# A change to a kernel

A Trainium2 kernel in raw Bass. Each change is traced through the code before it is run; then its result is given, and at the end why.

## The inputs

From the reference program:

~~~python
D_MODEL = 2048
BATCH = 1
SEQ = 512
DEPTH = 1
MLA_V_DIM = 128
MLA_HEADS = (D_MODEL // 2) // MLA_V_DIM
MLA_NOPE_DIM = 128
MLA_ROPE_DIM = 64
MLA_QK_DIM = MLA_NOPE_DIM + MLA_ROPE_DIM
Q_LORA_RANK = 512
KV_LORA_RANK = 512
ROPE_THETA = 10000.0
SWA_HEAD_DIM = 64
SWA_HEADS = (D_MODEL // 2) // SWA_HEAD_DIM
SWA_KV_HEADS = 2
SWA_GROUP = SWA_HEADS // SWA_KV_HEADS
WINDOW = 128
NUM_BUCKETS = 32
MAX_DISTANCE = 128
Q_BLOCK = 128
MIX_WIDTH = MLA_HEADS * MLA_V_DIM + SWA_HEADS * SWA_HEAD_DIM
D_FF = ((-(-8 * D_MODEL // 3)) + 255) // 256 * 256
IN_SIZES = (Q_LORA_RANK, KV_LORA_RANK, MLA_ROPE_DIM,
            SWA_HEADS * SWA_HEAD_DIM, SWA_KV_HEADS * SWA_HEAD_DIM, SWA_KV_HEADS * SWA_HEAD_DIM)
IN_WIDTH = sum(IN_SIZES)
RMS_EPS = 1e-6
NEG_INF = -1e30
kernel_name = "hymba_mla_swa_sink_t5_sandwich"
_drawn_inputs = setup_inputs
def setup_inputs(seed: int = 0) -> dict:
    key = jax.random.key(seed)
    ks = jax.random.split(key, 20)
    f32 = jnp.float32
    def w(k, shape, fan_in):
        return jax.random.normal(k, shape, f32) * fan_in ** -0.5
    def gain(k, shape):
        return 1.0 + 0.05 * jax.random.normal(k, shape, f32)
    x = jax.random.normal(ks[0], (BATCH, SEQ, D_MODEL), f32)
    positions = jnp.broadcast_to(jnp.arange(SEQ, dtype=jnp.int32)[None, :], (BATCH, SEQ))
    return {
        "x": x,
        "positions": positions,
        "g_mix_pre": gain(ks[1], (DEPTH, D_MODEL)),
        "w_in": w(ks[2], (DEPTH, D_MODEL, IN_WIDTH), D_MODEL),
        "g_cq": gain(ks[3], (DEPTH, Q_LORA_RANK)),
        "g_ckv": gain(ks[4], (DEPTH, KV_LORA_RANK)),
        "w_uq": w(ks[5], (DEPTH, Q_LORA_RANK, MLA_HEADS * MLA_QK_DIM), Q_LORA_RANK),
        "w_ukv": w(ks[6], (DEPTH, KV_LORA_RANK, MLA_HEADS * (MLA_NOPE_DIM + MLA_V_DIM)), KV_LORA_RANK),
        "sinks": 0.5 * jax.random.normal(ks[7], (DEPTH, SWA_HEADS), f32),
        "rel_bias": 0.5 * jax.random.normal(ks[8], (NUM_BUCKETS, SWA_HEADS), f32),
        "w_o": w(ks[9], (DEPTH, MIX_WIDTH, D_MODEL), MIX_WIDTH),
        "g_mix_post": gain(ks[10], (DEPTH, D_MODEL)),
        "g_ffn_pre": gain(ks[11], (DEPTH, D_MODEL)),
        "w_gate": w(ks[12], (DEPTH, D_MODEL, D_FF), D_MODEL),
        "w_up": w(ks[13], (DEPTH, D_MODEL, D_FF), D_MODEL),
        "w_down": w(ks[14], (DEPTH, D_FF, D_MODEL), D_FF),
        "g_ffn_post": gain(ks[15], (DEPTH, D_MODEL)),
    }
def setup_inputs(seed=0):
    import zlib
    import numpy as np
    out = dict(_drawn_inputs(seed))
    spreads = {}
    factors = {'sinks': 8.0}
    for name, (base, spread) in spreads.items():
        noise = np.random.default_rng([zlib.crc32(name.encode()), seed]).standard_normal(out[name].shape)
        drawn = base * np.exp(spread * noise) if base else spread * noise
        out[name] = __import__('jax').numpy.asarray(drawn.astype(out[name].dtype))
    for name, factor in factors.items():
        out[name] = (out[name] * factor).astype(out[name].dtype)
    return out
~~~

## The kernel

This version passes the check below. Parts that the changes do not touch are left out, as marked.

~~~python
import math
from contextlib import ExitStack
import numpy as np
import concourse.bass as bass
from concourse import mybir
F32 = mybir.dt.float32
F32R = mybir.dt.float32r
I32 = mybir.dt.int32
ALU = mybir.AluOpType
ACT = mybir.ActivationFunctionType
AX = mybir.AxisListType
P = 128
D = 2048
S = 512
DFF = 5632
TB = S // P
KD = D // P
LORA = 512
KL = LORA // P
# ... lines 20 to 24 left out
SWA_DIM = 64
WINDOW = 128
NUM_BUCKETS = 32
# ... lines 28 to 31 left out
MLA_SCALE = 1.0 / math.sqrt(NOPE + ROPE)
SWA_SCALE = 1.0 / math.sqrt(SWA_DIM)
C_Q, C_KV, C_KR, C_SQ = 0, 512, 1024, 1088
C_SK = C_SQ + SWA_HEADS * SWA_DIM
C_SV = C_SK + 128
IN_PANELS = ([("ckv", j, C_KV + P * j) for j in range(KL)] + [("cq", j, C_Q + P * j) for j in range(KL)]
             + [("kr", 0, C_KR), ("sk", 0, C_SK), ("sv", 0, C_SV)]
             + [("sq", j, C_SQ + P * j) for j in range(8)])
N_IN = len(IN_PANELS)
PAIRS = MLA_HEADS // 2
Q_MLA = N_IN
Q_OUT = Q_MLA + 2 * PAIRS
Q_FFN = Q_OUT + 16
BLOCKS = DFF // 512
PER_BLOCK = 12
# ... lines 47 to 53 stand in the diff
MAGIC = 12582912.0
def two_pi_pieces():
    point = 120
    rest = (31415926535897932384626433832795028841971 << point) // (5 * 10 ** 39)
    out = []
    for _ in range(4):
        shift = rest.bit_length() - 12
# ... lines 61 to 63 left out
def bucket_rows():
    dist = 255 - np.arange(BIAS_W)
# ... lines 66 to 71 left out
    rows = np.zeros((NUM_BUCKETS + 1, BIAS_W), np.float32)
    rows[bucket[valid], np.arange(BIAS_W)[valid]] = 1.0
# ... lines 74 to 79 left out
def build(nc, x, positions, g_mix_pre, w_in, g_cq, g_ckv, w_uq, w_ukv, sinks, rel_bias, w_o,
          g_mix_post, g_ffn_pre, w_gate, w_up, w_down, g_ffn_post, buckets, inv_freq, out):
    ctx = ExitStack()
    with ctx:
        base = nc.sbuf_base + 31 & ~31
        def sb(name, kb, shape, dt=F32):
            return nc.alloc_sbuf_tensor_at(name, shape, dt, offset=base + int(kb * 1024))
        def sem(name):
            return ctx.enter_context(nc.semaphore(name))
        assert nc.sbuf_top - base >= 207 * 1024
        raw = [sb(f"raw{i}", 8 * i, [P, 2048]) for i in range(2)]
        whi = [sb(f"whi{i}", 16 + 8 * i, [P, 2048], F32R) for i in range(2)]
        wlo = [sb(f"wlo{i}", 32 + 8 * i, [P, 2048], F32R) for i in range(2)]
        ident = sb("ident", 48, [P, P])
# ... lines 94 to 96 left out
        cos_t = sb("cos_t", 50, [P, S])
# ... lines 98 to 112 left out
        act_hi0 = sb("act_hi0", 54, [P, KD, S], F32R)
        act_lo0 = sb("act_lo0", 86, [P, KD, S], F32R)
# ... lines 115 to 122 left out
        ang, kk, kh = (sb(n, 164 + 2 * i, [P, S]) for i, n in enumerate(("ang", "kk", "kh")))
        w_ms, w_y, w_a = (sb(n, 170 + 2 * i, [P, S]) for i, n in enumerate(("w_ms", "w_y", "w_a")))
        rcol0 = sb("rcol0", 176, [P, TB, P])
        rrow0 = sb("rrow0", 160, [P, S])
        ckv = [sb("ckv_hi", 118, [P, KL, S], F32R), sb("ckv_lo", 126, [P, KL, S], F32R)]
        cq = [sb("cq_hi", 134, [P, KL, S], F32R), sb("cq_lo", 142, [P, KL, S], F32R)]
        craw = [sb("craw_kv", 150, [P, KL, S]), sb("craw_q", 162, [P, KL, S])]
        skd = sb("skd", 150, [P, 2, S])
        svt = sb("svt", 154, [P, S])
        kraw = sb("kraw", 158, [P, S])
        sqt = sb("sqt", 176, [P, S])
        sq_sum = sb("sq_sum", 204, [P, S])
# ... lines 135 to 153 stand in the diff
        mpt = [[sb("mpt0_hi", 150, [P, PT_W], F32R), sb("mpt0_lo", 155.5, [P, PT_W], F32R)],
               [sb("mpt1_hi", 186, [P, PT_W], F32R), sb("mpt1_lo", 191.5, [P, PT_W], F32R)]]
        kr = [sb("kr_hi", 162, [P, S], F32R), sb("kr_lo", 164, [P, S], F32R)]
        mp = [sb(f"mp{b}", 170 + 8 * b, [P, TB, S]) for b in range(2)]
        mixt = [[sb(f"mixt{kg}_hi", kb, [P, 4, S], F32R), sb(f"mixt{kg}_lo", kb + 8, [P, 4, S], F32R)]
                for kg, kb in enumerate((150, 166, 134, 118))]
        mixn = sb("mixn", 54, [P, TB, D])
# ... lines 161 to 163 left out
        act_hi = sb("act_hi", 118, [P, KD, S], F32R)
        act_lo = sb("act_lo", 150, [P, KD, S], F32R)
# ... lines 166 to 173 left out
        bank = [t[:, :] for t in pt_]
        bias_row = nc.dram_tensor("bias_row", (16, BIAS_W), F32, kind="Internal").ap()
        bias_all = nc.dram_tensor("bias_all", (P, 16 * BIAS_W), F32, kind="Internal").ap()
# ... lines 177 to 185 left out
        rows_out = sem("rows_out")
        pos_in = sem("pos_in")
        band_in = [sem(f"band_in{b}") for b in range(2)]
# ... lines 189 to 200 left out
        sines = sem("sines")
        act_h = sem("act_h")
        q_hi = sem("q_hi")
        s_exp = sem("s_exp")
        s_hi = sem("s_hi")
        s_out = sem("s_out")
# ... lines 207 to 213 left out
        lo_ready = sem("lo_ready")
        link_s = sem("link_s")
        brow_ready = sem("brow_ready")
        gain_cols = sem("gain_cols")
# ... lines 218 to 222 left out
        taken = sem("taken")
        normed = sem("normed")
        q_lo = sem("q_lo")
        s_max = sem("s_max")
        s_sink = sem("s_sink")
# ... lines 228 to 240 left out
        gained = sem("gained")
        g_done = sem("g_done")
        g_lo = sem("g_lo")
        y_ready = sem("y_ready")
        bias_mm = sem("bias_mm")
        gains_mm = sem("gains_mm")
        tr = sem("tr")
# ... lines 248 to 253 stand in the diff
        s_pv = sem("s_pv")
        m_proj = sem("m_proj")
        r_perm = sem("r_perm")
        m_qk = sem("m_qk")
        m_t = sem("m_t")
        m_pv = sem("m_pv")
        o_bank = sem("o_bank")
# ... lines 261 to 273 left out
        def k16(t):
            return t[:, :].rearrange("p (k n) -> p k n", k=KD)
        def k4(t, n=512):
            return t[:, 0:4 * n].rearrange("p (k n) -> p k n", k=4)
        def split_parts(q, slot):
# ... lines 279 to 282 left out
            for c0, w, a in ((0, NOPE, 0), (NOPE, ROPE, 2 * NOPE)):
                hi, lo = (k4(t, 384)[:, :, a:a + 2 * w].rearrange("p k (h n) -> p k h n", h=2)
# ... lines 285 to 302 left out
        UNITS = 16
        def split_hi(q, slot):
            nc.scalar.wait_ge(raw_in[slot], (q - slot) * 8 + 16)
            if not isinstance(q, int) or q >= 2:
                nc.scalar.wait_ge(used, q - 1)
            for dst, src, _ in split_parts(q, slot):
                last = nc.scalar.activation(dst, src, ACT.Copy)
            last.then_inc(hi_ready, 1)
        def split_lo(q, slot):
            nc.vector.wait_ge(hi_ready, q + 1)
            for hi, src, dst in split_parts(q, slot):
                last = nc.vector.tensor_tensor(dst, src, f(hi), ALU.subtract)
            last.then_inc(lo_ready, 1)
        def stat(u, kind):
            return st[:, u % 4, kind, :]
        MAXI, NEGM, SINKN, SINKE, TOTAL, RECI = range(6)
        def unit(u):
            return u // 4, u // 8, u % 4, (P if u % 4 == 0 else 0)
        def halves(u):
            first = 2 * u - (u + 3) // 4
            return [(kb, first + m) for m, kb in enumerate((1,) if u % 4 == 0 else (0, 1))]
        N_HALVES = halves(UNITS - 1)[-1][1] + 1
        def half_bank(h):
            return bank[4 + h % 3]
        def value_bank(h):
            return bank[3 if h % 2 and h < MLA_HEADS - 1 else 7]
# ... lines 329 to 335 stand in the diff
            return nc.vector.scalar_tensor_tensor(out=x1[:, t, a], in0=src[:, t, a], scalar=rstd[:, t:t + 1],
                                                  in1=x1[:, t, a], op0=ALU.mult, op1=ALU.add)
        def residual_times(src, t, a):
            return nc.scalar.activation(src[:, t, a], src[:, t, a], ACT.Copy, scale=rstd[:, t:t + 1])
        def residual_plus(src, t, a):
            return nc.gpsimd.tensor_tensor(x1[:, t, a], x1[:, t, a], src[:, t, a], ALU.add)
        NORM_GROUPS = ((0, 2), (2, 3), (3, 4))
# ... lines 343 to 353 left out
        def three(out_ap, a, b, first, last):
            nc.tensor.matmul(out_ap, a[0], b[0], start=first, stop=False)
            nc.tensor.matmul(out_ap, a[0], b[1], start=False, stop=False)
            return nc.tensor.matmul(out_ap, a[1], b[0], start=False, stop=last)
        block = ctx.enter_context(nc.Block())
        @block.sync
        def _(sp_):
            def fetch(q, src, view):
                if q >= 2:
                    sp_.wait_ge(lo_ready, q - 1)
# ... lines 364 to 382 left out
            def fetch_block(b):
                for j in range(PER_BLOCK):
                    slot = (Q_FFN + j) % 2
                    sp_.wait_ge(lo_ready, b * PER_BLOCK + (Q_FFN + j - 1))
                    if j < 8:
                        src = (wg_v, wu_v)[j % 2][:, :, bass.ds(b * 512 + P * (j // 2), P)]
                        sp_.dma_start(k16(raw[slot]), src).then_inc(raw_in[slot], 16)
# ... lines 390 to 395 left out
            sp_.wait_ge(lo_ready, Q_END - 1)
# ... lines 397 to 405 left out
        def _(pool):
# ... lines 407 to 434 left out
            for u in range(UNITS):
                lo = unit(u)[3]
                pool.wait_ge(s_reci, u + 1)
                blk = sp[u % 4][:, :, lo:256]
                nc.gpsimd.tensor_tensor(blk, blk, stat(u, RECI).unsqueeze(2).broadcast_to([P, 4, 256 - lo]),
                                        ALU.mult).then_inc(s_norm, 1)
            pool.wait_ge(s_out, UNITS)
            pool.wait_ge(used, N_IN)
            nc.gpsimd.memset(tri[:, :], 0.0).then_inc(made_m, 1)
# ... lines 444 to 449 left out
            pool.wait_ge(lo_ready, Q_FFN)
            hi, src, low = split_parts(Q_FFN, Q_FFN % 2)[0]
            nc.gpsimd.tensor_tensor(low, src, f(hi), ALU.subtract).then_inc(lo_ready, 1)
            pool.wait_ge(x_again, 16 * TB)
            for t in range(TB):
                for n in (2, 3):
                    pool.wait_ge(scaled, 2 * t + n - 1)
                    residual_plus(mixn, t, slice(512 * n, 512 * n + 512)).then_inc(x1_pool, 1)
# ... lines 458 to 464 left out
        def _(act):
            def copy_hi(dst, src, scale=None):
                if scale is None:
                    nc.scalar.activation(dst, src, ACT.Copy).then_inc(act_h, 1)
                else:
                    nc.scalar.activation(dst, src, ACT.Copy, scale=scale).then_inc(act_h, 1)
            def token_squares(src, junk):
                for t in range(TB):
                    if sumsqs[0]:
                        act.wait_ge(sumsq_x, sumsqs[0])
                    nc.scalar.activation(junk[:, :], src[:, t, :], ACT.Square,
                                         accum_out=ssum[:, t:t + 1]).then_inc(sumsq_x, 1)
# ... lines 477 to 485 left out
            for src in (g_ffn_pre, g_ckv, g_cq):
                rows = src[0].rearrange("(c p) -> c p", p=P)
                act.dma_start(gain_rows[at_row:at_row + rows.shape[0], :], rows).then_inc(rows_in, 16)
# ... lines 489 to 496 left out
            act.wait_ge(gain_cols, 1)
            for c in range(KD):
# ... lines 499 to 501 left out
                copy_hi(act_hi0[:, c, :], chunk_bank(c), gpre[:, c:c + 1])
# ... lines 503 to 507 left out
            split_hi(2, 0)
            act.wait_ge(brow_ready, 1)
            act.dma_start(bias_row, brow[:, :]).then_inc(row_out, 16)
            act.wait_ge(row_out, 16)
            act.dma_start(bias_all, bias_row.rearrange("h w -> (h w)").unsqueeze(0)
                          .broadcast_to([P, 16 * BIAS_W])).then_inc(rows_out, 16)
            act.dma_start(pos_i[:, :], positions.broadcast_to([P, S])).then_inc(pos_in, 16)
# ... lines 515 to 523 stand in the diff
                    n = q // KL
                    if j == 0 and n:
                        act.wait_ge(sumsq_c, n)
                    if j > 1:
                        act.wait_ge(sq_added, (KL - 1) * n + j - 1)
                    nc.scalar.activation((sqt if j else sq_sum)[:, :], craw[n][:, j, :],
                                         ACT.Square).then_inc(squares, 1)
                if q == 2:
                    act.wait_ge(angle_done, 1)
                    nc.scalar.activation(sin_t[:, :], ang[:, :], ACT.Sin).then_inc(sines, 1)
                    nc.scalar.activation(kk[:, :], ang[:, :], ACT.Sin, scale=0.5).then_inc(sines, 1)
                if q in (KL, 2 * KL):
# ... lines 536 to 538 left out
                    for i in range(KL):
                        act.wait_ge(normed, KL * n + i + 1)
                        copy_hi((ckv, cq)[n][0][:, i, :], craw[n][:, i, :])
                if what == "sk":
                    act.wait_ge(made, 11)
                    act.wait_ge(taken, q + 1)
                    for i in range(4):
                        g, e = i // 2, i % 2
                        rows = slice(64 * e, 64 * e + 64)
                        copy_hi(kpad[0][rows, g, e, :], skd[rows, g, :])
                if q == N_IN - 4:
                    act.wait_ge(taken, N_IN - 6)
                    split_queries_hi(0, 0)
                    split_queries_hi(0, 1)
                if q == N_IN - 8:
# ... lines 554 to 597 stand in the diff
                act.wait_ge(waited, value)
                copy_hi(dst, b)
            def exponentials(h):
                act.wait_ge(m_neg, h + 1)
                for i in range(TB):
                    blk = mp[h % 2][:, i, 0:P * (i + 1)]
                    nc.scalar.activation(blk, blk, ACT.Exp, bias=stat(h, NEGM)[:, i:i + 1],
                                         scale=MLA_SCALE, accum_out=stat(h, TOTAL)[:, i:i + 1]
                                         ).then_inc(m_exp, 1)
            def transposed_hi(h):
                if h >= 2:
                    act.wait_ge(m_pv, h - 1)
                for i, (o, w) in enumerate(PT_PARTS):
                    act.wait_ge(m_t, 3 * h + i + 1)
                    nc.scalar.activation(mpt[h % 2][0][:, o:o + w], bank[4 + i][:, 0:w],
                                         ACT.Copy).then_inc(m_hi, 1)
            def head_out(h):
                act.wait_ge(m_pv, h + 1)
                nc.scalar.activation(mix_m[:, h, :], value_bank(h), ACT.Copy).then_inc(m_out, 1)
# ... lines 617 to 628 left out
            for p in range(PAIRS):
# ... lines 630 to 638 left out
                if p == PAIRS - 1:
                    act.wait_ge(s_out, UNITS)
# ... lines 641 to 659 left out
            for i in range(16):
                q = Q_OUT + i
                if i % 4 == 3:
                    for t in range(TB):
                        if t < TB - 1:
                            act.wait_ge(o_bank, 3 * (i // 4) + t + 1)
                        else:
                            act.wait_ge(used, q + 1)
                        if i > 3 or t:
                            act.wait_ge(o_sq, 4 * (i // 4) + t)
                        nc.scalar.activation(junk4[:, 0:512], bank[4 * (i // 4 % 2) + t], ACT.Square,
                                             accum_out=ss4[:, t, i // 4:i // 4 + 1]).then_inc(o_sq, 1)
                        if i == 15:
                            norm_root(t, 3)
                            for u in ((), (0,), (1,), (2, 3))[t]:
                                act.wait_ge(o_taken, O_BASE - TB + u + 1)
                                act.wait_ge(rstd_ready, 1 + max(0, u - 1))
                                for n in (2, 3):
                                    residual_times(mixn, u, slice(512 * n, 512 * n + 512)).then_inc(scaled, 1)
# ... lines 679 to 715 left out
            for i, (t, cb) in enumerate(FINISH):
# ... lines 717 to 720 left out
                nc.scalar.activation(junk6[:, :], acc[:, t, 512 * cb:512 * cb + 512], ACT.Square,
                                     accum_out=ss4[:, t, cb:cb + 1]).then_inc(o_sq, 1)
# ... lines 723 to 729 left out
        def _(dve):
            chain = [0]
            def link(ins):
                chain[0] += 1
                ins.then_inc(link_s, 1)
                dve.wait_ge(link_s, chain[0])
            def sub_lo(dst, src, hi):
                lows[0] += 1
                dve.wait_ge(act_h, lows[0])
                nc.vector.tensor_tensor(dst, src, f(hi), ALU.subtract).then_inc(act_l, 1)
# ... lines 740 to 752 left out
            nc.vector.tensor_copy(gpre, bank[7][:, 0:KD]).then_inc(gain_cols, 1)
            def norm_column(col, count):
                dve.wait_ge(sumsq_x, TB * count)
                nc.vector.tensor_scalar(mean, ssum, 1.0 / D, EPS, ALU.mult, ALU.add).then_inc(mean_done, 1)
# ... lines 757 to 773 left out
            nc.vector.tensor_copy(gains[:, KD:], bank[7][:, KD:N_GAIN]).then_inc(gain_cols, 1)
            dve.wait_ge(bias_mm, 1)
            nc.vector.tensor_scalar(brow[:, :], bank[6][0:16, 0:BIAS_W], 1.0 / SWA_SCALE, None,
                                    ALU.mult).then_inc(brow_ready, 1)
# ... lines 778 to 780 left out
            def turns():
                dve.wait_ge(pos_in, 16)
                link(nc.vector.tensor_copy(ang[:, :], pos_i[:, :]))
                link(nc.vector.tensor_scalar(ang[:, :], ang[:, :], invf, None, ALU.mult))
                link(nc.vector.tensor_scalar(kk[:, :], ang[:, :], 1.0 / TWO_PI, MAGIC, ALU.mult, ALU.add))
                link(nc.vector.tensor_scalar(kk[:, :], kk[:, :], MAGIC, None, ALU.subtract))
                link(nc.vector.tensor_scalar(kh[:, :], kk[:, :], 1.0 / 2048, MAGIC, ALU.mult, ALU.add))
                link(nc.vector.tensor_scalar(kh[:, :], kh[:, :], MAGIC, None, ALU.subtract))
                link(nc.vector.scalar_tensor_tensor(out=kk[:, :], in0=kh[:, :], scalar=-2048.0, in1=kk[:, :],
                                                    op0=ALU.mult, op1=ALU.add))
            def angles():
                for c in two_pi_pieces():
                    link(nc.vector.scalar_tensor_tensor(out=ang[:, :], in0=kh[:, :], scalar=-2048.0 * c,
                                                        in1=ang[:, :], op0=ALU.mult, op1=ALU.add))
                    link(nc.vector.scalar_tensor_tensor(out=ang[:, :], in0=kk[:, :], scalar=-c, in1=ang[:, :],
                                                        op0=ALU.mult, op1=ALU.add))
                nc.vector.tensor_scalar(ang[:, :], ang[:, :], 3.1415925, -3.1415925, ALU.min,
                                        ALU.max).then_inc(angle_done, 1)
            def latent_norm(n):
                dve.wait_ge(sumsq_c, n + 1)
                nc.vector.tensor_scalar(w_ms[:, :], bank[2 + n], 1.0 / LORA, EPS, ALU.mult,
                                        ALU.add).then_inc(mean_done, 1)
                dve.wait_ge(root_done, n + 2)
                link(inverse_root(w_ms[:, :], w_y[:, :], w_y[:, :], w_a[:, :], w_a[:, :], w_y[:, :]))
                for i in range(KL):
                    nc.vector.scalar_tensor_tensor(out=craw[n][:, i, :], in0=craw[n][:, i, :],
                                                   scalar=(gckv, gcq)[n][:, i:i + 1], in1=w_y[:, :],
                                                   op0=ALU.mult, op1=ALU.mult).then_inc(normed, 1)
                for i in range(KL):
                    sub_lo((ckv, cq)[n][1][:, i, :], craw[n][:, i, :], (ckv, cq)[n][0][:, i, :])
            def split_queries_lo(gh, half):
# ... lines 812 to 861 stand in the diff
                        dve.wait_ge(s_exp, u + 1)
                        link(nc.vector.tensor_tensor(stat(u, MAXI), stat(u, TOTAL), stat(u, SINKE), ALU.add))
                        nc.vector.reciprocal(stat(u, RECI), stat(u, MAXI)).then_inc(s_reci, 1)
                if s == UNITS:
                    reciprocals()
                if s < UNITS:
                    gh, _, n, lo = unit(s)
                    dve.wait_ge(s_qk, s + 1)
                    if n == 0:
                        dve.wait_ge(band_in[gh % 2], 16 * (gh // 2 + 1))
                    if s >= 4:
                        dve.wait_ge(s_t, halves(s - 4)[-1][1] + 1)
# ... lines 874 to 881 left out
                    heads = slice(4 * gh, 4 * gh + 4)
                    nc.vector.scalar_tensor_tensor(out=stat(s, NEGM), in0=stat(s, MAXI), scalar=-SWA_SCALE,
                                                   in1=sink_neg[:, heads], op0=ALU.mult,
                                                   op1=ALU.min).then_inc(s_max, 1)
                    dve.wait_ge(s_max, s + 1)
                    nc.vector.tensor_tensor(stat(s, SINKN), stat(s, NEGM), sink[:, heads],
                                            ALU.add).then_inc(s_sink, 1)
                if s >= 3:
                    u = s - 3
                    for kb, h in halves(u):
                        dve.wait_ge(s_hi, h + 1)
                        nc.vector.tensor_tensor(spt[u % 2][1][:, kb, :], half_bank(h),
# ... lines 894 to 899 stand in the diff
                link(nc.vector.tensor_tensor(t_b[:, :], bank[7], sin_t[:, :], ALU.mult))
                nc.vector.tensor_tensor(t_a[:, :], t_a[:, :], t_b[:, :], ALU.add).then_inc(r_done, 1)
            dve.wait_ge(s_pv, UNITS)
            rotate(kraw[:, :], 0)
            sub_lo(kr[1][:, :], t_a[:, :], kr[0][:, :])
            def maxima(h):
# ... lines 906 to 909 left out
                for i in range(TB):
                    w = P * (i + 1)
                    dve.wait_ge(m_qk, 4 * h + i + 1)
                    nc.vector.tensor_tensor_reduce(
                        mp[h % 2][:, i, 0:w], bank[i][:, 0:w], tri[:, 384 - P * i:512], 1.0, -3e38,
                        ALU.add, ALU.max, stat(h, MAXI)[:, i:i + 1]).then_inc(m_max, 1)
                dve.wait_ge(m_max, 4 * h + 4)
                nc.vector.tensor_scalar(stat(h, NEGM), stat(h, MAXI), -MLA_SCALE, None,
                                        ALU.mult).then_inc(m_neg, 1)
            def probabilities(h):
                dve.wait_ge(m_exp, 4 * h + 4)
                link(nc.vector.reciprocal(stat(h, RECI), stat(h, TOTAL)))
                for i in range(TB):
                    blk = mp[h % 2][:, i, 0:P * (i + 1)]
                    nc.vector.tensor_scalar(blk, blk, stat(h, RECI)[:, i:i + 1], None,
                                            ALU.mult).then_inc(m_norm, 1)
# ... lines 926 to 941 left out
            for p in range(PAIRS):
# ... lines 943 to 949 left out
                for hh in range(2):
                    rows, other = slice(64 * hh, 64 * hh + 64), slice(64 - 64 * hh, 128 - 64 * hh)
# ... lines 952 to 969 left out
            def group_rstd(t0, t1, n_squares, n_root, n_rstd, meanwhile):
# ... lines 971 to 973 left out
                nc.vector.tensor_scalar(mean[:, c], ssum[:, c], 1.0 / D, EPS, ALU.mult,
                                        ALU.add).then_inc(mean_done, 1)
# ... lines 976 to 983 left out
            for i in range(16):
# ... lines 985 to 988 left out
                if i % 4 == 3:
                    cb = i // 4
                    for t in range(TB):
                        def take(t):
                            nc.vector.tensor_tensor(mixn[:, t, 512 * cb:512 * cb + 512], bank[4 * (cb % 2) + t],
                                                    gpost[:, 512 * cb:512 * cb + 512], ALU.mult
                                                    ).then_inc(o_taken, 1)
# ... lines 996 to 1023 left out
            def feed(b, panels=PER_BLOCK):
                for j in range(panels):
# ... lines 1026 to 1040 left out
                    if j >= 8:
                        cb = j - 8
                        for t in range(TB):
                            if t < TB - 1:
                                dve.wait_ge(d_bank, b * 12 + (3 * cb + t + 1))
                            else:
                                dve.wait_ge(used, q + 1)
                            a = acc[:, t, 512 * cb:512 * cb + 512]
                            nc.vector.tensor_tensor(a, a, bank[(4, 0)[cb % 2] + t], ALU.add).then_inc(o_taken, 1)
# ... lines 1050 to 1055 left out
            def last_lo(cb):
                q = Q_END - 4 + cb
                dve.wait_ge(hi_ready, q + 1)
                hi, low = last_down(cb)
                nc.vector.tensor_tensor(low, k4(raw[q % 2]), f(hi), ALU.subtract).then_inc(lo_ready, 1)
            last_lo(2)
            for i, (t, cb) in enumerate(FINISH):
# ... lines 1063 to 1066 left out
                nc.vector.tensor_tensor(a, a, bank[(i + 4) % 8], ALU.add).then_inc(o_taken, 1)
                if t >= 2 and cb:
                    times_gain(t, cb - 1)
                if cb == 3:
# ... lines 1071 to 1075 left out
                    residual(acc, t, slice(shared(t).stop, D)).then_inc(y_ready, 1)
        @block.tensor
        def _(pe):
            pe.wait_ge(made, 7)
            pe.wait_ge(gpre_in, 16)
            nc.tensor.transpose(bank[7][:, 0:KD], gpre_rows[:, :], ident[0:KD, 0:KD]).then_inc(gains_mm, 1)
            def transposed_and_multiplied(src, before, wait_src, w_panel, operand):
                hi, lo = k16(whi[w_panel % 2]), k16(wlo[w_panel % 2])
# ... lines 1084 to 1093 left out
                for k in range(KD):
                    if k + AHEAD < KD:
                        transpose_chunk(k + AHEAD)
                    if k == 0:
                        pe.wait_ge(lo_ready, w_panel + 1)
# ... lines 1099 to 1101 left out
                last.then_inc(used, 1)
            def norm_row(col, count):
                pe.wait_ge(rcol_ready, count)
                for t in range(TB):
                    last = nc.tensor.transpose(bank[7][:, P * t:P * t + P], col[:, t, :], ident[:, :])
                last.then_inc(rrow_mm, 1)
# ... lines 1108 to 1110 left out
            transposed_and_multiplied(xin, 0, x_ready, 0, (act_hi0, act_lo0))
            pe.wait_ge(gain_cols, 1)
            pe.wait_ge(rows_in, 48)
            nc.tensor.transpose(bank[7][:, KD:N_GAIN], gain_rows[:, :],
                                ident[0:N_GAIN - KD, 0:N_GAIN - KD]).then_inc(gains_mm, 1)
            pe.wait_ge(bias_src_in, 32)
            nc.tensor.matmul(bank[6][0:16, 0:BIAS_W], relaug[:, :], bsel[:, :], start=True,
                             stop=True).then_inc(bias_mm, 1)
# ... lines 1119 to 1144 stand in the diff
                        pe.wait_ge(q_lo, 2 * gh + 2)
                    if s == 0:
# ... lines 1147 to 1153 stand in the diff
                    for cc in range(2):
                        dst = bank[(s + 1) % 2 * 2 + cc].rearrange("p (e k) -> p e k", e=2)[:, :, lo:256]
                        last = three(dst, [qs[gh % 2][i][:, cc, P * n:P * n + P] for i in range(2)],
                                     [kpad[i][:, g, :, keys] for i in range(2)], True, True)
# ... lines 1158 to 1163 stand in the diff
                            pe.wait_ge(s_lo, h - 2)
                        for cc in range(2):
                            for e in range(2):
                                o = P * (2 * e + cc)
                                last = nc.tensor.transpose(half_bank(h)[:, o:o + P],
                                                           sp[u % 4][:, 2 * cc + e, P * kb:P * kb + P], ident[:, :])
                        last.then_inc(s_t, 1)
                if s >= 4:
                    u = s - 4
                    gh, g, n, lo = unit(u)
                    if u >= 1:
                        pe.wait_ge(s_out, u)
                    parts = [(kb, e, h) for kb, h in halves(u) for e in range(2)]
                    for m, (kb, e, h) in enumerate(parts):
                        pe.wait_ge(s_lo, h + 1)
                        c0 = 64 - 64 * e
                        last = three(bank[7][:, 0:256],
                                     [vpad[i][:, n - 1 + kb, g, c0:c0 + P] for i in range(2)],
# ... lines 1182 to 1187 stand in the diff
            permute(kraw[:, :], 0)
            def rotary_queries(p):
                q = Q_MLA + 2 * p
                pe.wait_ge(lo_ready, q + 1)
                if p:
                    pe.wait_ge(m_max, 4 * (2 * p - 1) + 1)
                hi, lo = k4(whi[q % 2], 384), k4(wlo[q % 2], 384)
                for k in range(KL):
                    r = [w[:, k, 2 * NOPE:384] for w in (hi, lo)]
                    last = three(bank[0], r, (cq[0][:, k, :], cq[1][:, k, :]), k == 0, k == KL - 1)
                last.then_inc(m_proj, 1)
            def queries(p, hh):
# ... lines 1200 to 1202 left out
                hi, lo = k4(whi[q % 2], 384), k4(wlo[q % 2], 384)
# ... lines 1204 to 1207 left out
                last.then_inc((m_proj, used)[hh], 1)
            def keys_of(p, hh):
                hi, lo = k4(whi[(Q_MLA + 1) % 2]), k4(wlo[(Q_MLA + 1) % 2])
# ... lines 1211 to 1215 left out
            def values_of(p, half, b):
                hi, lo = k4(whi[(Q_MLA + 1) % 2]), k4(wlo[(Q_MLA + 1) % 2])
                for t in (2 * half, 2 * half + 1):
                    for k in range(KL):
                        v = [w[:, k, :].rearrange("p (h n) -> p h n", h=2)[:, :, P:256] for w in (hi, lo)]
                        dst = b[:, 256 * (t % 2):256 * (t % 2) + 256]
                        last = three(dst.rearrange("p (h n) -> p h n", h=2),
                                     [ckv[i][:, k, P * t:P * t + P] for i in range(2)], v, k == 0, k == KL - 1)
                last.then_inc((m_proj, used)[half], 1)
            def scores(h):
# ... lines 1226 to 1238 left out
                for i in range(TB):
                    w = max(256, P * (i + 1))
                    rows = slice(64 * hh, 64 * hh + 64)
# ... lines 1242 to 1269 left out
            def out_products(i, order):
                q = Q_OUT + i
                cb, kg = i // 4, KG_ORDER[i % 4]
                hi, lo = k4(whi[q % 2]), k4(wlo[q % 2])
# ... lines 1274 to 1336 left out
            def feed(b, panels=PER_BLOCK):
                first = isinstance(b, int) and b == 0
                for j in range(1 if first else 0, panels):
# ... lines 1340 to 1343 left out
                    if j < 8:
                        dst = bank[2 * (j % 2) + i % 2]
# ... lines 1346 to 1349 left out
                        hi, lo = k16(whi[slot]), k16(wlo[slot])
# ... lines 1351 to 1353 left out
                    else:
                        d = j - 8
                        hi, lo = k4(whi[slot]), k4(wlo[slot])
# ... lines 1357 to 1375 left out
            for i, (t, cb) in enumerate(FINISH):
                hi, lo = last_down(cb)
# ... lines 1378 to 1403 left out
~~~

## The check

Each version is built for the chip and then run in the instruction-level simulator with its race detector on. The run must end, and the outputs must be finite and agree with the reference within bounds. A version can fail by a data race, a semaphore race, a deadlock, NaN or inf, wrong values, a read of memory that it has not written, or a refusal by the build. The simulator fills memory that was never written with NaN and refuses most reads of bytes that still belong to an earlier tile.

## Change 1, to the kernel above

~~~diff
--- before.py
+++ after.py
@@ -47,7 +47,7 @@
 Q_END = Q_FFN + PER_BLOCK * BLOCKS
 KG_ORDER = [2, 3, 0, 1]
 CHUNK_BANKS = 6
-AHEAD = 4
+AHEAD = 5
 BIAS_W = 384
 PT_W = 512 + 384 + 512
 TWO_PI = 2.0 * math.pi
@@ -135,19 +135,19 @@
         sq = sb("sq", 162, [P, 8, S])
         kpad = [sb("kpad_hi", 178, [P, 2, 2, S], F32R), sb("kpad_lo", 186, [P, 2, 2, S], F32R)]
         vpad = [sb("vpad_hi", 194, [P, TB, 2, 192], F32R), sb("vpad_lo", 200, [P, TB, 2, 192], F32R)]
-        mix_s = sb("mix_s", 54, [P, 8, S])
+        mix_s = sb("mix_s", 102, [P, 8, S])
         spt = [[sb(f"spt{b}_hi", 70 + 8 * b, [P, 2, 512], F32R), sb(f"spt{b}_lo", 74 + 8 * b, [P, 2, 512], F32R)]
                for b in range(2)]
         qs = [[sb(f"qs{b}_hi", kb, [P, 2, S], F32R), sb(f"qs{b}_lo", kb + 4, [P, 2, S], F32R)]
               for b, kb in enumerate((150, 94))]
-        bias_t = [sb(f"bias{b}", 102 + 4 * b, [P, 4, 256]) for b in range(2)]
-        sp = [sb(f"sp{b}", kb, [P, 4, 256]) for b, kb in enumerate((110, 114, 86, 90))]
+        bias_t = [sb(f"bias{b}", 54 + 8 * b, [P, 4, 256]) for b in range(2)]
+        sp = [sb(f"sp{b}", kb, [P, 4, 256]) for b, kb in enumerate((58, 86, 90, 66))]
         qn = [sb("qn_hi", 70, [P, 2, S], F32R), sb("qn_lo", 74, [P, 2, S], F32R)]
         kn = [sb("kn_hi", 78, [P, 2, S], F32R), sb("kn_lo", 82, [P, 2, S], F32R)]
         vn = [sb("vn_hi", 86, [P, TB, 256], F32R), sb("vn_lo", 90, [P, TB, 256], F32R)]
         qr = [sb(f"qr{hh}", 94 + 2 * hh, [P, S], F32R) for hh in range(2)]
-        mix_m = sb("mix_m", 98, [P, 8, S])
-        tri = sb("tri", 114, [P, S])
+        mix_m = sb("mix_m", 54, [P, 8, S])
+        tri = sb("tri", 98, [P, S])
         t_sb = sb("t_sb", 197, [P, S])
         t_a = sb("t_a", 199, [P, S])
         t_b = sb("t_b", 201, [P, S])
@@ -248,6 +248,7 @@
         rrow_mm = sem("rrow_mm")
         used = sem("used")
         sumsq_c = sem("sumsq_c")
+        h_head = sem("h_head")
         sv_t = sem("sv_t")
         s_qk = sem("s_qk")
         s_t = sem("s_t")
@@ -329,7 +330,7 @@
         def mix_chunk(c):
             return mix_m[:, c, :] if c < 8 else mix_s[:, c - 8, :]
         def in_bank(q):
-            return bank[(0, 1, 5)[q % 3]]
+            return bank[(0, 1, 5)[q % 3] if q < N_IN - 1 else 4]
         def chunk_bank(c):
             return bank[1 + c % CHUNK_BANKS]
         def residual(src, t, a):
@@ -515,9 +516,51 @@
             def split_queries_hi(gh, half):
                 nc.scalar.activation(qs[gh % 2][0][:, half, :], sq[:, 2 * gh + half, :],
                                      ACT.Copy).then_inc(q_hi, 1)
+            def load_band(gh):
+                act.dma_start(bias_t[gh % 2][:, :, :],
+                              bass.AP(tensor=bias_all.tensor, offset=4 * gh * BIAS_W + 127,
+                                      ap=[[16 * BIAS_W - 1, P], [BIAS_W, 4], [1, 256]])
+                              ).then_inc(band_in[gh % 2], 16)
+            def window(s):
+                if s >= 5:
+                    u = s - 5
+                    gh, _, n, _ = unit(u)
+                    act.wait_ge(s_pv, u + 1)
+                    nc.scalar.activation(mix_s[:, 2 * gh:2 * gh + 2, P * n:P * n + P],
+                                         bank[7][:, 0:256].rearrange("p (c n) -> p c n", c=2),
+                                         ACT.Copy).then_inc(s_out, 1)
+                if 3 <= s < UNITS + 3:
+                    u = s - 3
+                    if u >= 2:
+                        act.wait_ge(s_pv, u - 1)
+                    for kb, h in halves(u):
+                        act.wait_ge(s_t, h + 1)
+                        nc.scalar.activation(spt[u % 2][0][:, kb, :], half_bank(h), ACT.Copy).then_inc(s_hi, 1)
+                if s < UNITS:
+                    gh, _, n, lo = unit(s)
+                    act.wait_ge(s_max, s + 1)
+                    for hd in range(4):
+                        nc.scalar.activation(sp[s % 4][:, hd, lo:256], sp[s % 4][:, hd, lo:256], ACT.Exp,
+                                             bias=stat(s, NEGM)[:, hd:hd + 1], scale=SWA_SCALE,
+                                             accum_out=stat(s, TOTAL)[:, hd:hd + 1])
+                    act.wait_ge(s_sink, s + 1)
+                    nc.scalar.activation(stat(s, SINKE), stat(s, SINKN), ACT.Exp).then_inc(s_exp, 1)
+                    first = 1 if gh else 2
+                    if n in (first, first + 1) and gh + 1 < 4:
+                        if gh >= 1:
+                            act.wait_ge(s_qk, 4 * gh)
+                        split_queries_hi(gh + 1, n - first)
+                    if n == 3 and gh + 2 < 4:
+                        load_band(gh + 2)
             for q in range(N_IN):
                 what, j, _ = IN_PANELS[q]
-                if q:
+                if q == N_IN - 1:
+                    act.wait_ge(rows_out, 16)
+                    act.wait_ge(h_head, 1)
+                    load_band(0)
+                    window(0)
+                    window(1)
+                elif q:
                     split_hi(q + 2, q % 2)
                 if what in ("ckv", "cq"):
                     act.wait_ge(taken, q + 1)
@@ -554,44 +597,11 @@
                     act.wait_ge(sv_t, 1)
                     copy_hi(vpad[0][:, :, :, 64:128], bank[4].rearrange("p (b g d) -> p b g d", b=TB, g=2))
             act.wait_ge(used, N_IN)
-            def load_band(gh):
-                act.dma_start(bias_t[gh % 2][:, :, :],
-                              bass.AP(tensor=bias_all.tensor, offset=4 * gh * BIAS_W + 127,
-                                      ap=[[16 * BIAS_W - 1, P], [BIAS_W, 4], [1, 256]])
-                              ).then_inc(band_in[gh % 2], 16)
-            act.wait_ge(rows_out, 16)
-            load_band(0)
             load_band(1)
-            for s in range(UNITS + 5):
-                if s >= 5:
-                    u = s - 5
-                    gh, _, n, _ = unit(u)
-                    act.wait_ge(s_pv, u + 1)
-                    nc.scalar.activation(mix_s[:, 2 * gh:2 * gh + 2, P * n:P * n + P],
-                                         bank[7][:, 0:256].rearrange("p (c n) -> p c n", c=2),
-                                         ACT.Copy).then_inc(s_out, 1)
-                if 3 <= s < UNITS + 3:
-                    u = s - 3
-                    if u >= 2:
-                        act.wait_ge(s_pv, u - 1)
-                    for kb, h in halves(u):
-                        act.wait_ge(s_t, h + 1)
-                        nc.scalar.activation(spt[u % 2][0][:, kb, :], half_bank(h), ACT.Copy).then_inc(s_hi, 1)
-                if s < UNITS:
-                    gh, _, n, lo = unit(s)
-                    act.wait_ge(s_max, s + 1)
-                    for hd in range(4):
-                        nc.scalar.activation(sp[s % 4][:, hd, lo:256], sp[s % 4][:, hd, lo:256], ACT.Exp,
-                                             bias=stat(s, NEGM)[:, hd:hd + 1], scale=SWA_SCALE,
-                                             accum_out=stat(s, TOTAL)[:, hd:hd + 1])
-                    act.wait_ge(s_sink, s + 1)
-                    nc.scalar.activation(stat(s, SINKE), stat(s, SINKN), ACT.Exp).then_inc(s_exp, 1)
-                    if n in (1, 2) and gh + 1 < 4:
-                        if gh >= 1:
-                            act.wait_ge(s_qk, 4 * gh)
-                        split_queries_hi(gh + 1, n - 1)
-                    if n == 3 and gh + 2 < 4:
-                        load_band(gh + 2)
+            for s in range(2, UNITS + 5):
+                window(s)
+                if s == UNITS + 1:
+                    split_hi(N_IN + 1, (N_IN + 1) % 2)
             act.wait_ge(r_done, 1)
             copy_hi(kr[0][:, :], t_a[:, :])
             def copy_from(waited, value, dst, b):
@@ -812,50 +822,7 @@
                 dve.wait_ge(q_hi, 2 * gh + half + 1)
                 nc.vector.tensor_tensor(qs[gh % 2][1][:, half, :], sq[:, 2 * gh + half, :],
                                         f(qs[gh % 2][0][:, half, :]), ALU.subtract).then_inc(q_lo, 1)
-            for q in range(N_IN):
-                what, j, _ = IN_PANELS[q]
-                b = in_bank(q)
-                def take(dst, rows=slice(0, P)):
-                    return nc.vector.tensor_tensor(dst, b[rows, :], rrow0[rows, :], ALU.mult)
-                dve.wait_ge(used, q + 1)
-                if what in ("ckv", "cq"):
-                    take(craw[q // KL][:, j, :]).then_inc(taken, 1)
-                elif what == "kr":
-                    take(kraw[0:64, :], slice(0, 64))
-                    take(kraw[64:128, :], slice(0, 64)).then_inc(taken, 1)
-                elif what == "sk":
-                    for i in range(4):
-                        g, e = i // 2, i % 2
-                        last = take(skd[64 * e:64 * e + 64, g, :], slice(64 * g, 64 * g + 64))
-                    last.then_inc(taken, 1)
-                elif what == "sv":
-                    take(svt[:, :]).then_inc(taken, 1)
-                else:
-                    take(sq[:, j, :]).then_inc(taken, 1)
-                if q:
-                    split_lo(q + 2, q % 2)
-                if q == 1:
-                    turns()
-                if q == 2:
-                    angles()
-                if q == 3:
-                    dve.wait_ge(sines, 2)
-                    link(nc.vector.tensor_tensor(kk[:, :], kk[:, :], kk[:, :], ALU.mult))
-                    link(nc.vector.tensor_scalar(cos_t[:, :], kk[:, :], -2.0, 1.0, ALU.mult, ALU.add))
-                if q in (KL, 2 * KL):
-                    latent_norm(q // KL - 1)
-                if q == N_IN - 4:
-                    split_queries_lo(0, 0)
-                    split_queries_lo(0, 1)
-                if what == "sk":
-                    for i in range(4):
-                        g, e = i // 2, i % 2
-                        rows = slice(64 * e, 64 * e + 64)
-                        sub_lo(kpad[1][rows, g, e, :], skd[rows, g, :], kpad[0][rows, g, e, :])
-                if q == N_IN - 8:
-                    sub_lo(vpad[1][:, :, :, 64:128], bank[4].rearrange("p (b g d) -> p b g d", b=TB, g=2),
-                           vpad[0][:, :, :, 64:128])
-            for s in range(UNITS + 3):
+            def window(s):
                 def reciprocals():
                     if 1 <= s < UNITS + 1:
                         u = s - 1
@@ -894,6 +861,55 @@
                                                 f(spt[u % 2][0][:, kb, :]), ALU.subtract).then_inc(s_lo, 1)
                 if s < UNITS and s % 4 >= 2 and s // 4 + 1 < 4:
                     split_queries_lo(s // 4 + 1, s % 4 - 2)
+            for q in range(N_IN):
+                what, j, _ = IN_PANELS[q]
+                b = in_bank(q)
+                if q == N_IN - 1:
+                    window(0)
+                    window(1)
+                def take(dst, rows=slice(0, P)):
+                    return nc.vector.tensor_tensor(dst, b[rows, :], rrow0[rows, :], ALU.mult)
+                dve.wait_ge(used, q + 1)
+                if what in ("ckv", "cq"):
+                    take(craw[q // KL][:, j, :]).then_inc(taken, 1)
+                elif what == "kr":
+                    take(kraw[0:64, :], slice(0, 64))
+                    take(kraw[64:128, :], slice(0, 64)).then_inc(taken, 1)
+                elif what == "sk":
+                    for i in range(4):
+                        g, e = i // 2, i % 2
+                        last = take(skd[64 * e:64 * e + 64, g, :], slice(64 * g, 64 * g + 64))
+                    last.then_inc(taken, 1)
+                elif what == "sv":
+                    take(svt[:, :]).then_inc(taken, 1)
+                else:
+                    take(sq[:, j, :]).then_inc(taken, 1)
+                if 0 < q < N_IN - 1:
+                    split_lo(q + 2, q % 2)
+                if q == 1:
+                    turns()
+                if q == 2:
+                    angles()
+                if q == 3:
+                    dve.wait_ge(sines, 2)
+                    link(nc.vector.tensor_tensor(kk[:, :], kk[:, :], kk[:, :], ALU.mult))
+                    link(nc.vector.tensor_scalar(cos_t[:, :], kk[:, :], -2.0, 1.0, ALU.mult, ALU.add))
+                if q in (KL, 2 * KL):
+                    latent_norm(q // KL - 1)
+                if q == N_IN - 4:
+                    split_queries_lo(0, 0)
+                    split_queries_lo(0, 1)
+                if what == "sk":
+                    for i in range(4):
+                        g, e = i // 2, i % 2
+                        rows = slice(64 * e, 64 * e + 64)
+                        sub_lo(kpad[1][rows, g, e, :], skd[rows, g, :], kpad[0][rows, g, e, :])
+                if q == N_IN - 8:
+                    sub_lo(vpad[1][:, :, :, 64:128], bank[4].rearrange("p (b g d) -> p b g d", b=TB, g=2),
+                           vpad[0][:, :, :, 64:128])
+            for s in range(2, UNITS + 3):
+                window(s)
+            split_lo(N_IN + 1, (N_IN + 1) % 2)
             def rotate(src, n):
                 link(nc.vector.tensor_tensor(t_a[:, :], src, cos_t[:, :], ALU.mult))
                 dve.wait_ge(r_perm, n + 1)
@@ -1119,26 +1135,7 @@
             def latent_sum(n):
                 pe.wait_ge(sq_added, (KL - 1) * (n + 1))
                 nc.tensor.matmul(bank[2 + n], ones[:, :], sq_sum[:, :], start=True, stop=True).then_inc(sumsq_c, 1)
-            for q in range(1, N_IN):
-                pe.wait_ge(lo_ready, q + 1)
-                if q >= 3:
-                    pe.wait_ge(taken, q - 2)
-                hi, lo = k16(whi[q % 2]), k16(wlo[q % 2])
-                for k in range(KD):
-                    last = three(in_bank(q), (hi[:, k, :], lo[:, k, :]), (act_hi0[:, k, :], act_lo0[:, k, :]),
-                                 k == 0, k == KD - 1)
-                last.then_inc(used, 1)
-                if q == 1:
-                    pe.wait_ge(gain_cols, 2)
-                    norm_row(rcol0, 1)
-                if q in (KL, 2 * KL):
-                    latent_sum(q // KL - 1)
-                if q == N_IN - 8:
-                    pe.wait_ge(taken, N_IN - 8)
-                    for t in range(TB):
-                        last = nc.tensor.transpose(bank[4][:, P * t:P * t + P], svt[:, P * t:P * t + P], ident[:, :])
-                    last.then_inc(sv_t, 1)
-            for s in range(UNITS + 4):
+            def window(s):
                 if s < UNITS:
                     gh, g, n, lo = unit(s)
                     if n == 0:
@@ -1147,7 +1144,7 @@
                         pe.wait_ge(mean_done, 3)
                         pe.wait_ge(act_l, N_SV)
                     if s == 1:
-                        pe.wait_ge(taken, N_IN)
+                        pe.wait_ge(taken, N_IN - 2)
                     if s >= 2:
                         pe.wait_ge(s_max, s - 1)
                     keys = slice(P * n - P + lo, P * n + P)
@@ -1158,6 +1155,8 @@
                     last.then_inc(s_qk, 1)
                 if 3 <= s < UNITS + 3:
                     u = s - 3
+                    if u == 0:
+                        pe.wait_ge(taken, N_IN)
                     pe.wait_ge(s_norm, u + 1)
                     for kb, h in halves(u):
                         if h >= 3:
@@ -1182,6 +1181,32 @@
                                      [spt[u % 2][i][:, kb, 256 * e:256 * e + 256] for i in range(2)],
                                      m == 0, m == len(parts) - 1)
                     last.then_inc(s_pv, 1)
+            for q in range(1, N_IN):
+                if q == N_IN - 1:
+                    window(0)
+                    window(1)
+                pe.wait_ge(lo_ready, q + 1)
+                if q >= 3:
+                    pe.wait_ge(taken, q - 2)
+                hi, lo = k16(whi[q % 2]), k16(wlo[q % 2])
+                for k in range(KD):
+                    last = three(in_bank(q), (hi[:, k, :], lo[:, k, :]), (act_hi0[:, k, :], act_lo0[:, k, :]),
+                                 k == 0, k == KD - 1)
+                    if q == N_IN - 1 and k == 3:
+                        last.then_inc(h_head, 1)
+                last.then_inc(used, 1)
+                if q == 1:
+                    pe.wait_ge(gain_cols, 2)
+                    norm_row(rcol0, 1)
+                if q in (KL, 2 * KL):
+                    latent_sum(q // KL - 1)
+                if q == N_IN - 8:
+                    pe.wait_ge(taken, N_IN - 8)
+                    for t in range(TB):
+                        last = nc.tensor.transpose(bank[4][:, P * t:P * t + P], svt[:, P * t:P * t + P], ident[:, :])
+                    last.then_inc(sv_t, 1)
+            for s in range(2, UNITS + 4):
+                window(s)
             def permute(src, n):
                 nc.tensor.matmul(bank[7], rot[:, :], src, start=True, stop=True).then_inc(r_perm, 1)
             pe.wait_ge(s_out, UNITS)
~~~

### Trace

1. Hunks in order.
- AHEAD 4→5: transposes run further ahead in banks 1..6.
- SBUF map (KiB): mix_s 102-118, bias0 54-58, bias1 62-66, sp0..3 at 58, 86, 90, 66, mix_m 54-70, tri 98-100.
- New semaphore h_head.
- in_bank(18) becomes bank 4 (N_IN = 8+3+8 = 19).
- ACT: load_band and window move up; windows 0 and 1 run at q=18 after h_head. load_band(1) comes after `used` 19, split_hi(20) after window 17, and the group 0 query split moves to n = 2, 3.
- DVE: windows 0 and 1 precede the take of q=18; split_lo(20) follows the windows.
- PE: windows 0 and 1 precede panel 18, whose k==3 increments h_head. Unit 1 waits `taken` 17; window 3 waits `taken` 19.

2. AHEAD. chunk_bank(c) is 1 + c%6. At trip k the transpose of chunk k+5 takes the bank of chunk k-1, whose copies fed the matmuls of trip k-1, so it is already consumed. At k=0 chunk 5 goes to bank 6; at k=1 chunk 6 reuses bank 1 (chunk 0); the last is k=10, chunk 15, bank 4. Distance 5 is below the 6 banks, and bank 0 accumulates separately. The waits inside transpose_chunk are left out. In the second use, priming adds bank 5, which the last output column held for t=1; NORM_GROUPS puts t=0 and t=1 in the first group, so a normed row follows the use of banks 4 and 5. The exact wait is in left-out lines; nothing printed contradicts it.

3. Which act chunks die at h_head? act_hi0 chunk k is at 54+2k, act_lo0 chunk k at 86+2k. After k=3 of the last panel, 54-62 and 86-94 are free. bias0 (54-58) covers hi chunks 0, 1; sp0 (58-62) hi 2, 3; sp1 (86-90) lo 0, 1; sp2 (90-94) lo 2, 3. The ACT queue does `act.wait_ge(h_head, 1)` and then load_band(0). DVE waits `band_in[gh % 2]` at 16 before it writes sp0, and writes sp1 later in the same queue. h_head sits on the third matmul of k=3, and the Trainium skill's TensorE page says matmuls start and complete in program order. The early accesses lie wholly in dead chunks.

4. Which new accesses need the whole panel finished? bias1 (62-66, hi 4, 5) follows ACT's `used` 19. sp3 (66-70) and sp2 are written in DVE windows 3 and 2, after DVE's own `used` 19 at q=18. spt (70-86), qs[1] (94-102) and mix_s (102-118) begin in window 2 or later. The old schedule would have split qs[1] in window 1; `first = 1 if gh else 2` moves it to window 2, after `act.wait_ge(used, N_IN)`.

5. Does a cycle arise at q=18? PE after panel 17: window 0 needs q_lo 2 (DVE at q=15), mean_done 3 and act_l N_SV, all from earlier panels. Window 1 needs `taken` 17, which DVE gives at q=16. Panel 18 needs lo_ready 19: DVE does split_lo(18) at q=16. It also needs `taken` 16. None needs a window result. DVE window 0 waits s_qk 1 and band_in, hence h_head, which PE reaches without DVE. ACT window 0 waits s_max 1, then s_sink 1; DVE window 1 gets s_exp 1 from it. ACT reaches q=18 after split_hi(19), needing used 18, from panel 17. DVE then waits `used` 19, which PE gives. No cycle.

6. PSUM. Window 0 writes banks 2, 3, whose latent sums DVE read before mean_done 3. Window 1 writes 0 and 1: panel 15 used bank 0, panel 16 bank 1, and both are taken at `taken` 17. Panel 17 is in bank 5, panel 18 in bank 4. Bank 4's earlier content is the svt transpose, read by ACT and then by DVE's sub_lo; does PE wait for both? sub_lo waits act_h and increments act_l, and window 0's `pe.wait_ge(act_l, N_SV)` precedes panel 18. N_SV's definition is left out, but the wait guards the vpad copies, which are those reads. Window 2 reuses banks 2, 3 after s_max 1; window 3 reuses 0, 1 after s_max 2. The first half transpose, h=0 in bank 4, comes after `taken` 19, as does h=1 in bank 5. No bank conflict follows.

7. Query splits. At s=2 DVE waits q_hi 3, at s=3 q_hi 4; ACT emits them in windows 2 and 3 after s_max 3 and 4, which DVE increments earlier in the same windows. In window 3 ACT first waits s_t 1: PE gives it after s_norm 1, which Pool gives from s_reci 1, made in DVE window 1. PE window 4 needs q_lo 4, issued in DVE window 3. Unit 5 onward keeps n = 1, 2: s_qk 4 protects qs[0]. The last group reads sq chunks 6, 7; chunk 7 was taken before window 2. Closed.

8. Bands. bias0 is reloaded at s=3 after s_max 4, so units 0..3 have read it; DVE asks 32 at unit 8. bias1 is asked for 16 at unit 4 and 32 at unit 12. Counts match (gh//2+1).

9. split_hi(20, 0): raw_in[0] needs 176 and `used` 19. SP's fetch(20) waits lo_ready 19, given at q=16. DVE skips q=18 and issues split_lo(20) after window 18, waiting hi_ready 21; ACT issues it after window 17 with no need of that low part. split_hi(19) and split_lo(19) remain at q=17. Both slots are (20)%2 = 0, and lo_ready stays in order, since split_lo(19) at q=17 comes before split_lo(20). rotary_queries(0) needs lo_ready 20 only.

10. Later life of the moved buffers. tri (98-100) covers qs[1] lo; Pool's memset waits s_out 16 and `used` 19, hence the last scores. mix_m (54-70) is written only after m_pv 1, and PE begins the heads after s_out 16, so bias, sp0 and sp3 are dead. mix_s ends at 118, where ckv begins; 102-116 formerly held mix_m and tri.
   mixn (54-86) now overlays mix_m instead of mix_s. Could `take(0)` overwrite a live head? mix_m feeds kg 0 and 1, and KG_ORDER ends 0, 1. The first mixn write, at i=3, waits o_bank 1 (t=0 complete over all kg), so PE has used every chunk's hi and lo copies, and the reads that made them are finished. The write is ordered.
   The reload of x uses left-out addresses and waits. If it lands on 86-118, its old guard had to cover mix_m, read last; mix_s is split earlier and tri's last read precedes the last head's output. This is the least visible place.

11. Names and legality: windows are defined before their calls and see `split_queries_*`; Pool touches only SBUF; no operand form is new. SBUF's extent does not grow.

12. Nothing printed leads to a fault. The riskiest new access is the bias0 and sp0/sp1 writing while panel 18 still runs; it is closed by `last.then_inc(h_head, 1)` at k == 3 with ACT's wait. Residual doubt lies in the left-out transpose waits and the x reload. The forecast is that the version passes.

Verdict before the run: it passes the check (chance of passing: 83 in 100).

### Result

The version passed the check.

## Why change 1 passed

A near version failed with a data race:

~~~text
RaceCondition: Single-core race (core 0)
WRITE(qs1_hi_104) without proper synchronization with prior op READ(act_lo0_64) which is PE instruction #967, but this WRITE is only synchronized with PE instructions through #965.
Prior Instruction I-4144 :  PE Matmult out=[dt.float32@bank4_set:[[512, 128], [1, 512]]] in=[dt.float32r@act_lo0_64_set+2048:[[8192, 128], [1, 512]], dt.float32r@whi0_51_set+512:[[2048, 128], [1, 128]]] start_tensor_calc=False stop_tensor_calc=False tile_size=(128, 128) tile_position=(0, 0) 
[cut]
~~~

From that version to this one:

~~~diff
--- before.py
+++ after.py
@@ -546,8 +546,9 @@
                     act.wait_ge(s_sink, s + 1)
                     nc.scalar.activation(stat(s, SINKE), stat(s, SINKN), ACT.Exp).then_inc(s_exp, 1)
-                    if n in (1, 2) and gh + 1 < 4:
+                    first = 1 if gh else 2
+                    if n in (first, first + 1) and gh + 1 < 4:
                         if gh >= 1:
                             act.wait_ge(s_qk, 4 * gh)
-                        split_queries_hi(gh + 1, n - 1)
+                        split_queries_hi(gh + 1, n - first)
                     if n == 3 and gh + 2 < 4:
                         load_band(gh + 2)
@@ -596,4 +597,5 @@
                     act.wait_ge(sv_t, 1)
                     copy_hi(vpad[0][:, :, :, 64:128], bank[4].rearrange("p (b g d) -> p b g d", b=TB, g=2))
+            act.wait_ge(used, N_IN)
             load_band(1)
             for s in range(2, UNITS + 5):
~~~

The tight place is act storage that ACT reuses while panel 18 still reads it. `h_head` fires on the last product of k = 3, so only chunks 0 to 3 are free: 54-62 and 86-94 KiB. `bias0`, `sp0` and `sp1` lie inside that. `qs1_hi` at 94-98 is act_lo0 chunks 4 and 5.

In the near version `if n in (1, 2)` made ACT's `window(1)` write `qs1_hi` with only the `h_head` wait behind it. The message fits exactly: the read at `act_lo0_64_set+2048` is chunk 4 (512 elements each), PE #967 is the second product of k = 4 into bank 4, and the write is ordered only through #965, the last product of k = 3. Now `first = 1 if gh else 2` puts that split in window 2, behind `act.wait_ge(used, N_IN)`.

The same added wait guards `load_band(1)`, whose `bias1` at 62-66 covers act_hi0 chunks 4 and 5. Without it the load would likely race too (not run separately). The rule is the checker's, shown by the message: a write must be ordered after the last read of the bytes. The chunk arithmetic comes from the code.

The trace in hindsight. The forecast was right. Steps 3 and 4 decided it: they listed the chunks dead at `h_head` and placed `qs[1]` and `bias1` behind `used` 19, the edges that the near version lacked. Step 2 rested on left-out transpose waits. Step 10 rested on left-out lines for the x reload and for DVE's wait before its first `mixn` write; `o_bank` is printed only on ACT's side there. The pass settles those doubts for the simulator, not for the chip.

To carry over. When work is moved under a still-running matmul panel behind a mid-panel semaphore, compute which operand chunks are dead at that increment and check every write of the moved stage, side tasks such as operand splits and the next band load included, against that range.
